# A change to a kernel

A Trainium2 kernel in Tile. Each change is traced through the code before it is run; then its result is given, and at the end why.

## The inputs

From the reference program:

~~~python
D_MODEL = 2048
BATCH = 1
SEQ = 256
DEPTH = 1
DEC_BATCH = 8
DEC_SEQ = 8
PAST_LEN = 2048
PAGE_SIZE = 128
MIX_WIDTH = D_MODEL
LRU_WIDTH = MIX_WIDTH // 2
LRU_BLOCKS = 8
LRU_BLOCK = LRU_WIDTH // LRU_BLOCKS
CONV_WIDTH = 4
LRU_C = 8.0
RWKV_WIDTH = MIX_WIDTH - LRU_WIDTH
RWKV_HEAD = 64
RWKV_HEADS = RWKV_WIDTH // RWKV_HEAD
DECAY_LORA = 64
A_LORA = 64
G_LORA = 160
SHIFT_WIDTH = 3 * RWKV_WIDTH + DECAY_LORA + A_LORA + G_LORA
P_TOTAL = 2 * LRU_WIDTH + SHIFT_WIDTH
RWKV_SPLITS = [RWKV_WIDTH, 2 * RWKV_WIDTH, 3 * RWKV_WIDTH,
               3 * RWKV_WIDTH + DECAY_LORA, 3 * RWKV_WIDTH + DECAY_LORA + A_LORA]
DECAY_SCALE = math.exp(-0.5)
N_MEM = 256
X_HEADS = 4
X_HEAD_DIM = D_MODEL // X_HEADS
D_FF = 4 * D_MODEL
LN_EPS = 1e-5
GN_EPS = 64e-5
ALPHA = (2 * DEPTH) ** 0.25
BETA = (8 * DEPTH) ** -0.25
kernel_name = "hymba_rglru_rwkv7_memxattn_step"
~~~

The reference program's inputs, by name, type and shape:

~~~text
x_prompt: float32 [1, 256, 2048]
x_sample: float32 [8, 8, 2048]
mem_prompt: float32 [1, 256, 2048]
cache_mem_k: float32 [1, 8, 256, 4, 512]
cache_mem_v: float32 [1, 8, 256, 4, 512]
state_lru_h: float32 [1, 8, 1024]
state_lru_conv: float32 [1, 8, 3, 1024]
state_rwkv_S: float32 [1, 8, 16, 64, 64]
state_rwkv_shift: float32 [1, 8, 3360]
w_in: float32 [1, 2048, 5408]
lru_conv_w: float32 [1, 4, 1024]
lru_conv_b: float32 [1, 1024]
lru_wa: float32 [1, 8, 128, 128]
lru_ba: float32 [1, 1024]
lru_wx: float32 [1, 8, 128, 128]
lru_bx: float32 [1, 1024]
lru_L: float32 [1, 1024]
rwkv_mu: float32 [1, 3360]
rwkv_w0: float32 [1, 1024]
rwkv_w_up: float32 [1, 64, 1024]
rwkv_a0: float32 [1, 1024]
rwkv_a_up: float32 [1, 64, 1024]
rwkv_g_up: float32 [1, 160, 1024]
rwkv_k_k: float32 [1, 1024]
rwkv_k_a: float32 [1, 1024]
rwkv_r_k: float32 [1, 16, 64]
rwkv_ln_w: float32 [1, 1024]
rwkv_ln_b: float32 [1, 1024]
w_out: float32 [1, 2048, 2048]
ln1_g: float32 [1, 2048]
ln1_b: float32 [1, 2048]
xa_wq: float32 [1, 2048, 2048]
xa_wk: float32 [1, 2048, 2048]
xa_wv: float32 [1, 2048, 2048]
xa_wo: float32 [1, 2048, 2048]
ln2_g: float32 [1, 2048]
ln2_b: float32 [1, 2048]
mlp_w1: float32 [1, 2048, 8192]
mlp_w2: float32 [1, 8192, 2048]
ln3_g: float32 [1, 2048]
ln3_b: float32 [1, 2048]
~~~

## The kernel

This version passes the check below. Parts that the changes do not touch are left out, as marked.

~~~python
import math
from contextlib import ExitStack
import numpy as np
import concourse.bass as bass
import concourse.tile as tile
from concourse import mybir
F32 = mybir.dt.float32
F32R = mybir.dt.float32r
AF = mybir.ActivationFunctionType
ALU = mybir.AluOpType
AX = mybir.AxisListType
PSUM = bass.MemoryType.PSUM
DRAM = bass.MemoryType.DRAM
D = 2048
NTOK = 320
NP = 256
KT = 16
HD = 64
NPAIR = 8
ALPHA = 2.0 ** 0.25
DECAY = math.exp(-0.5)
LN_EPS = 1e-5
GN_EPS = 64e-5
XSCALE = 512 ** -0.5
LRU_C = 8.0
T_CODE = [24, 25, 26]
WIN_TILES = []
# ... lines 28 to 30 left out
def _groups(n, first):
    g, m = [], 0
    while m < n:
        s = first if m == 0 else 1
        g.append((m, s))
        m += s
    return g
G_IN = _groups(len(WIN_TILES), 4)
G_SQ = _groups(16, 4)
G_V = [(0, 4), (4, 4), (8, 4), (12, 4)]
G_WO = [(0, 4), (4, 2)] + [(m, 1) for m in range(6, 16)]
C_ID, C_BO, C_ONE, C_ML, C_MU = 0, 128, 256, 384, 384 + 320
C_BM = C_MU + 256
C_MB = C_BM + 8
C_N = C_MB + 64
def _const_block():
# ... lines 47 to 49 left out
    c[:, C_BO:C_BO + 128] = (p[:, None] // 64 == p[None, :] // 64)
    c[:, C_ONE:C_ONE + 128] = 1.0
    t = np.arange(64)
    low = (t[:, None] > t[None, :]).astype(np.float32)
    same = (t[:, None] // 8 == t[None, :] // 8).astype(np.float32)
    up, upi = low.T, low.T + np.eye(64, dtype=np.float32)
    ml = np.stack([low] * 4 + [low * same], 1)
    mu = np.stack([np.stack([up, upi], 1), np.stack([up * same, upi * same], 1)], 1)
    c[:, C_ML:C_ML + 320] = np.tile(ml.reshape(64, 320), (2, 1))
    c[:, C_MU:C_MU + 256] = np.tile(mu.reshape(64, 256), (2, 1))
    c[:, C_BM:C_BM + 8] = (p[:, None] % 64 // 8 == np.arange(8)[None, :])
    off = (t[:, None] // 32 == t[None, :] // 32) & (t[:, None] // 16 > t[None, :] // 16)
    c[:, C_MB:C_MB + 64] = np.tile(off, (2, 1))
    return c
VEC = {}
_n = 0
for _name, _w in (("mu", 27), ("w0", 8), ("a0", 8), ("kk", 8), ("ka", 8), ("rk", 8), ("lnw", 8), ("lnb", 8),
                  ("cw0", 8), ("cw1", 8), ("cw2", 8), ("cw3", 8), ("cb", 8), ("ba", 8), ("bx", 8), ("lam", 8),
                  ("g1", 16), ("b1", 16), ("g2", 16), ("b2", 16), ("g3", 16), ("b3", 16),
                  ("h0", 64), ("sh", 216), ("cv", 192)):
    VEC[_name] = _n
    _n += _w
NVEC = _n
DER = {}
_n = 0
for _name, _w in (("w0h", 8), ("a0h", 8), ("ka2", 8), ("ka1", 8), ("nba", 8), ("bxh", 8), ("sp8", 8), ("nsp8", 8),
                  ("t0", 8), ("t1", 8), ("t2", 8), ("t3", 8), ("eps", 1), ("geps", 1), ("mdec", 1), ("pdec", 1)):
    DER[_name] = _n
    _n += _w
NDER = _n
NTMP = 18
NPB = 3
MARGIN = 0.3
QUEUE = 0.7
KSTEP = 0.0
class Sched:
    def __init__(self):
        self.clock = 0.0
        self.free = {"V": 0.0, "A": 0.0, "G": 0.0}
        self.tasks = []
        self.cur = None
        self.poll = lambda: None
    def account(self, e, op, a, k):
        out = a[0] if a else k["out"]
        n = 1
        for d in out.shape[1:]:
            n *= d
        if e == "T":
            m = a[1].shape[-1]
            if a[1].dtype == F32R:
                c = max(n / 2400.0, 0.107)
            else:
                c = max(m / 128 * 0.214, 4 * n / 2400.0)
                c *= 0.3 if m <= 32 else 0.75 if m <= 64 else 1.0
            self.clock += c
            if self.cur is not None:
                self.cur.t = max(self.cur.t, self.clock + 0.2)
            return
        if e == "V":
            c = 0.06 + 5.5e-3 * n if op == "reciprocal" else 0.12 + 1.06e-3 * n
        elif e == "A":
            c = 0.22 + 0.75e-3 * n
        else:
            c = 0.15 + 2.1e-3 * n
        t = self.clock if self.cur is None else max(self.clock, self.cur.t)
        end = max(self.free[e], t) + c
        self.free[e] = end
        if self.cur is not None:
            self.cur.t = end + 0.1
    def dma(self, t=2.5):
        if self.cur is not None:
            self.cur.t = max(self.clock, self.cur.t) + t
    def add(self, gen, name=None, after=0.0, eng=None):
        self.tasks.append(Task(gen, name, self.clock + after, eng is None, eng))
    def run(self, gen, name=None):
        task = Task(gen, name, self.clock)
        self.tasks.append(task)
        self.step(task)
    def alive(self, name):
        return any(t.name == name for t in self.tasks)
    def step(self, task):
        prev, self.cur = self.cur, task
        task.t = max(task.t, self.clock)
        try:
            x = next(task.gen)
            task.pe = x == PE
            task.eng = x if x in self.free else None
            if isinstance(x, float):
                task.t = max(task.t, self.clock) + x
        except StopIteration:
            self.tasks.remove(task)
        self.cur = prev
    def tick(self, budget=2.0):
        c0 = self.clock
        self.poll()
        moved = True
        while moved:
            moved = False
            for task in list(self.tasks):
                if task not in self.tasks:
                    continue
                if task.pe:
                    ok = task.t + MARGIN <= self.clock and self.clock - c0 <= budget
                else:
                    ok = task.t <= self.clock + 0.1
                    if task.eng:
                        ok = ok and self.free[task.eng] <= self.clock + QUEUE
                if ok:
                    self.step(task)
                    moved = True
    def drain(self, upto=None):
        while self.tasks and (upto is None or self.alive(upto)):
            t = min(self.tasks, key=lambda t: t.t)
            if t.pe:
                self.clock = max(self.clock, t.t)
            self.step(t)
class Task:
    def __init__(self, gen, name, t, pe=True, eng=None):
        self.gen, self.name, self.t, self.pe, self.eng = gen, name, t, pe, eng
PE = "PE"
class Eng:
    def __init__(self, eng, e, sch):
        self._x = (eng, e, sch)
    def __getattr__(self, op):
        eng, e, sch = self._x
        f = getattr(eng, op)
        def call(*a, **k):
            r = f(*a, **k)
            sch.account(e, op, a, k)
            return r
        return call
class Stream:
    def __init__(self, nc, sch, A, V, G, raw, hp, lp, srcs, ahead_load, ahead_conv):
        self.nc, self.sch, self.A, self.V, self.G = nc, sch, A, V, G
        self.raw, self.hp, self.lp = raw, hp, lp
        self.srcs = srcs
        self.al, self.ac = ahead_load, ahead_conv
        self.n_load = self.n_conv = 0
        self.r, self.c = {}, {}
        self.on_pool = lambda k: False
        self.pend = []
        sch.poll = self.poll
    def poll(self, upto=None):
        while self.pend:
            k, t, h, l, when = self.pend[0]
            if when > self.sch.clock and (upto is None or k > upto):
                return
            self.pend.pop(0)
            cur, self.sch.cur = self.sch.cur, None
            if self.on_pool(k):
                self.G.tensor_tensor(l, t, h.bitcast(F32), op=ALU.subtract)
            else:
                self.V.tensor_sub(l, t, h.bitcast(F32))
            self.sch.cur = cur
    def load(self):
        k = self.n_load
        t = self.raw.tile([128, 1024], F32, name="wraw")
        self.nc.sync.dma_start(t, self.srcs[k])
        self.r[k] = t
        self.n_load += 1
    def conv(self):
        k = self.n_conv
        t = self.r.pop(k)
        h = self.hp.tile([128, 1024], F32R, name="wh")
        l = self.lp.tile([128, 1024], F32R, name="wl")
        cur, self.sch.cur = self.sch.cur, None
        self.A.copy(h, t)
        self.sch.cur = cur
        self.pend.append((k, t, h, l, self.sch.free["A"]))
        self.c[k] = (h, l)
        self.n_conv += 1
    def get(self, i):
        while self.n_load < min(len(self.srcs), i + 1 + self.al):
            self.load()
        while self.n_conv < min(self.n_load, i + 1 + min(i, self.ac)):
            self.conv()
        self.poll(i)
        return self.c.pop(i)
def body(ctx, tc, I, O):
    nc = tc.nc
    ctx.enter_context(tc.manual_schedule())
    sch = Sched()
    V, A, G, T = (Eng(e, n, sch) for e, n in ((nc.vector, "V"), (nc.scalar, "A"), (nc.gpsimd, "G"), (nc.tensor, "T")))
    mult, add, sub, mx = ALU.mult, ALU.add, ALU.subtract, ALU.max
    cst = ctx.enter_context(tc.tile_pool(name="cst", bufs=1))
    up = ctx.enter_context(tc.tile_pool(name="units", bufs=1))
    rawp = ctx.enter_context(tc.tile_pool(name="wraw", bufs=4))
    hp = ctx.enter_context(tc.tile_pool(name="wh", bufs=3))
    lp = ctx.enter_context(tc.tile_pool(name="wl", bufs=3))
    psp = ctx.enter_context(tc.tile_pool(name="ps", bufs=8, space=PSUM))
    drp = ctx.enter_context(tc.tile_pool(name="dr", bufs=1, space=DRAM))
    def ax():
        return psp.tile([128, 512], F32, name="ps")
    K = cst.tile([128, C_N], F32, name="K")
    W = cst.tile([128, NVEC], F32, name="W")
    E = cst.tile([128, NDER], F32, name="E")
# ... lines 246 to 248 left out
    ML = K[:, C_ML:C_ML + 320].rearrange("p (c s) -> p c s", c=5)
    MU = K[:, C_MU:C_MU + 256].rearrange("p (c a t) -> p c a t", c=2, a=2)
    BM = K[:, C_BM:C_BM + 8]
    MB = K[:, C_MB:C_MB + 64]
    def vec(name, i, w=1):
        return W[:, VEC[name] + i:VEC[name] + i + w]
    def der(name, i=0, w=1):
        return E[:, DER[name] + i:DER[name] + i + w]
    sh_out = cst.tile([128, 27, 9], F32, name="sh_out")
    cv_out = cst.tile([128, 8, 9, 3], F32, name="cv_out")
    h_out = cst.tile([128, 8, 9], F32, name="h_out")
    srcs = []
    base = {}
    def reg(key, name, i0, n):
        base[key] = len(srcs)
        srcs.extend(I[name][i0 + i] for i in range(n))
    reg("w_in", "w_in", 0, 2 * len(WIN_TILES))
    reg("wk", "wk", 0, 32)
    reg("wv", "wv", 0, 24)
# ... lines 268 to 276 left out
    def mm_piece(i, p, g, act, N, ps, after=None):
# ... lines 278 to 292 left out
    def mm_group(first, g, act, N, after=None):
        ps = [ax() for _ in range(g)]
        for p in range(2 * g):
            mm_piece(first + p, p, g, act, N, ps, after)
        return ps
    def linear(name, groups, act, N, epilogue, last=None):
        pos = base[name]
        for m0, g in groups:
            ps = mm_group(pos, g, act, N, last if (m0, g) == groups[-1] else None)
            pos += 2 * g
            for i in range(g):
                epilogue(m0 + i, ps[i])
    def unit(i, n=NTOK, dt=F32R):
        return up.tile([128, 4, n], dt, tag=f"u{i}", name=f"u{i}")
    class Act:
        def __init__(self, units, n=NTOK, prod=None):
            self.H = [None] * 4
            self.L = [None] * 4
            self.units, self.n, self.prod = units, n, prod
            self.made = 0
            self.ahead = 2
        def need(self, kt):
            if self.prod is not None:
                while self.made <= min(kt, KT - 1):
                    self.prod(self.made)
                    self.made += 1
        def _get(self, kt):
            q = kt // 4
            if self.H[q] is None:
                self.H[q] = self.units[2 * q](self.n)
                self.L[q] = self.units[2 * q + 1](self.n)
            return q, kt % 4
        def h(self, kt):
            q, r = self._get(kt)
            return self.H[q][:, r, :]
        def l(self, kt):
            q, r = self._get(kt)
            return self.L[q][:, r, :]
        def __call__(self, kt):
            return self.h(kt), self.l(kt)
        def put(self, kt, raw, pool=False):
            h, l = self(kt)
            A.copy(h, raw)
            if pool:
                G.tensor_tensor(l, raw, h.bitcast(F32), op=sub)
            else:
                V.tensor_sub(l, raw, h.bitcast(F32))
    U = [lambda n, i=i: unit(i, n) for i in range(12)]
    Yraw = [unit(8 + i, dt=F32) for i in range(4)]
    def yt(m):
        return Yraw[m // 4][:, m % 4, :]
    def derive():
# ... lines 345 to 370 left out
        V.tensor_mul(t2, t2, t0)
        V.tensor_scalar(t3, lam, -1.0, 0.0, op0=mult, op1=mx)
        V.scalar_tensor_tensor(t3, t2, 2.0, t3, op0=mult, op1=add)
        V.tensor_scalar(der("sp8", 0, 8), t3, LRU_C, None, op0=mult)
        V.tensor_scalar(der("nsp8", 0, 8), t3, -LRU_C, None, op0=mult)
    mk = drp.tile([16, 128, NP], F32, name="mk")
    mv = drp.tile([128, 2, D], F32, name="mv")
    with ExitStack() as mx_ctx:
        tp = mx_ctx.enter_context(tc.tile_pool(name="tmp", bufs=NTMP))
        pp = mx_ctx.enter_context(tc.tile_pool(name="pair", bufs=NPB))
        p2 = mx_ctx.enter_context(tc.tile_pool(name="pair2", bufs=2))
        p1 = mx_ctx.enter_context(tc.tile_pool(name="one", bufs=1))
        def tmp(n=NTOK):
            return tp.tile([128, 352], F32, name="t")[:, :n]
        xr = {}
        def x_tile(kt):
            xr[kt] = t = tmp()
            nc.sync.dma_start(t, I["x"][kt // 2][:, kt % 2, :])
            if kt % 2 and st.n_load < 4:
                st.load()
            if kt == 7:
                nc.sync.dma_start(W, I["vecs"])
                nc.sync.dma_start(K, I["cst"])
        def x_prod(kt):
            while len(xr) < min(kt + 4, KT):
                x_tile(len(xr))
            X.put(kt, xr[kt], pool=kt % 2 == 1)
            if kt == 12:
                sch.add(derive(), "der", 1.0)
        X = Act(U[0:8], prod=x_prod)
        x_tile(0)
        st.load()
        code = p1.tile([128, NTOK], F32, name="code")
        sg = p1.tile([128, 2, NTOK], F32, name="sg")
        d1 = p1.tile([128, NTOK], F32, name="d1")
        nc.gpsimd.memset(d1, 0.0)
        MS = 64 * 16 + 16
        bm = [drp.tile([45 * MS], F32, name=f"bm{i}") for i in range(2)]
        bx = [drp.tile([45 * MS], F32, name=f"bx{i}") for i in range(2)]
        for i in range(2):
            nc.gpsimd.dma_start(bx[i][0:40960].rearrange("(p n) -> p n", p=128), d1)
            nc.gpsimd.dma_start(bx[i][40960:40960 + 5760].rearrange("(p n) -> p n", p=128), d1[:, :45])
        def blocks(t, h):
            return bass.AP(tensor=t.tensor, offset=t.offset + 4 * h * MS, ap=[[64, 64], [8 * MS, 5], [1, 64]])
        def diag(t):
            return bass.AP(tensor=t.tensor, offset=t.offset, ap=[[MS, 40], [64, 16], [1, 16]])
# ... lines 417 to 433 left out
        def codes(i, ps):
            z = tmp()
            yield from shifted(24 + i, ps, z)
            yield
            if i == 0:
                A.activation(code[0:64], z[0:64], AF.Tanh)
                A.copy(code[64:128], z[64:128])
            else:
                o = sg[:, i - 1, :]
                A.activation(o, z, AF.Tanh, scale=0.5)
                yield
                V.tensor_scalar(o, o, 0.5, 0.5, op0=mult, op1=add)
        def starts(ap):
            return [ap[:, 0:NP].rearrange("p (c t) -> p c t", t=64)[:, :, 0],
                    ap[:, NP:NTOK].rearrange("p (b t) -> p b t", t=8)[:, :, 0]]
        def c5(ap):
            return ap.rearrange("p (c t) -> p c t", t=64)
        HS = (slice(0, 64), slice(64, 128))
        LW = {}
        def loras(p):
            LW[p] = p2.tile([128, 128], F32, name="lw")
            nc.sync.dma_start(LW[p], I["lora"][p, :, 0])
        def mm(o, a, b, start=True, stop=True):
            T.matmul(o, a, b, start=start, stop=stop, skip_group_check=True)
        def rwkv(p, zr, zk, zv):
            while sch.alive("codes"):
                yield 0.5
            lw = LW.pop(p)
# ... lines 462 to 485 left out
            kk = k2
            V.tensor_scalar(kk, pn[:, :NTOK], 1e-24, None, op0=mx)
            yield PE
            pb = ax()
# ... lines 490 to 492 left out
            bv = pp.tile([128, NTOK], F32, name="bv")
# ... lines 494 to 501 left out
            AR = pp.tile([128, 5, 2, 64], F32, name="AR")
            BK = p1.tile([128, 5, 2, 64], F32, name="BK")
# ... lines 504 to 513 left out
            M1 = pp.tile([128, 5, 64], F32, name="M1")
# ... lines 515 to 518 left out
            PT = pp.tile([128, 12], F32, name="PT")
# ... lines 520 to 527 left out
            BT = pp.tile([128, 4, 2, 64], F32, name="BT")
# ... lines 529 to 535 left out
            VT = pp.tile([128, 4, 64], F32, name="VT")
# ... lines 537 to 543 left out
            N1 = pp.tile([128, 4, 64], F32, name="N1")
# ... lines 545 to 552 left out
            MN = pp.tile([128, 4, 2, 64], F32, name="MN")
# ... lines 554 to 557 left out
            G4 = pp.tile([128, 2, 2, 64], F32, name="G4")
            B4 = pp.tile([128, 2, 64], F32, name="B4")
            UV = pp.tile([128, 2, 64], F32, name="UV")
            p4 = []
            for i, h in enumerate(HS):
                p4.append(ax())
                mm(p4[i][:, 0:128], BK[h, 4, :, :], AR[h, 4, :, :])
                mm(p4[i][:, 128:192], BK[h, 4, :, :], ident[h, h])
                mm(p4[i][64:128, 192:256], zv[h, 256:320], ident[h, h])
            yield
            for i in range(2):
                V.tensor_mul(G4[:, i], p4[i][:, 0:128].rearrange("p (a t) -> p a t", a=2), MU[:, 1])
                A.copy(B4[:, i], p4[i][:, 128:192])
                A.copy(UV[64:128, i], p4[i][64:128, 192:256])
            while sch.alive(("rwkv", p - 2)):
                yield 1.0
            lg = p2.tile([128, 2, 128], F32, name="lg")
            nc.sync.dma_start(lg, I["lora"][p, :, 1:3])
            S0 = p2.tile([128, 8, 64], F32, name="S0")
            nc.sync.dma_start(S0, I["S0"][p])
            while "XT" not in inv:
                yield 1.0
            XT = inv["XT"]
# ... lines 581 to 584 left out
            S = None
            for c in range(4):
                pr = ax()
                for h in HS:
                    if c:
                        mm(pr[h, 0:64], AR[h, c, 0, :], S[h, :], True, False)
                    mm(pr[h, 0:64], MN[h, c, 0, :], VT[h, c, :], not c, True)
                R = p2.tile([128, 64], F32, name="R")
                V.tensor_copy(R, pr[:, 0:64])
                if c:
                    ts_ = p2.tile([128, 64], F32, name="ts")
                    G.tensor_scalar(ts_, S, PT[:, c:c + 1], None, op0=mult)
                yield PE
                for h in HS:
                    mm(pr[h, 64:128], XT[h, c, :], R[h, :])
                Uc = p2.tile([128, 64], F32, name="U")
                V.tensor_copy(Uc, pr[:, 64:128])
                yield PE
                for h in HS:
                    mm(pr[h, 128:192], BT[h, c, 0, :], Uc[h, :], True, False)
                    mm(pr[h, 128:192], BT[h, c, 1, :], VT[h, c, :], False, True)
                Sn = p2.tile([128, 64], F32, name="S")
                if c:
                    V.scalar_tensor_tensor(Sn, pr[:, 128:192], PT[:, c:c + 1], ts_, op0=mult, op1=add)
                else:
                    V.tensor_scalar(Sn, pr[:, 128:192], PT[:, 0:1], None, op0=mult)
                for h in HS:
                    q = po[h, c * 64:c * 64 + 64]
# ... lines 613 to 616 left out
                S = Sn
                yield PE
            nc.gpsimd.dma_start(O["Sp"][p], S)
            o = tmp()
            A.copy(o[:, :NP], po[:, :NP])
            while "po" not in smp:
                yield 1.0
            A.copy(o[:, NP:NTOK], smp["po"][:, 0:64])
# ... lines 625 to 648 left out
        def invert(p, M1, res):
            b = p % 2
            yield
            for h in range(2):
                nc.sync.dma_start(blocks(bm[b], h), M1[HS[h]])
            sch.dma()
            Mp = p1.tile([40, 16, 16], F32, name="Mp")
            Xp = p1.tile([40, 16, 16], F32, name="Xp")
            tt = p1.tile([40, 64], F32, name="tt")
            yield
            nc.sync.dma_start(Mp, diag(bm[b]))
            sch.dma()
            Mb = p1.tile([128, 5, 64], F32, name="Mb")
            nc.gpsimd.tensor_tensor(Mb, M1, MB[:, None, :].to_broadcast([128, 5, 64]), op=mult)
            nc.gpsimd.memset(Xp, 0.0)
            nc.gpsimd.memset(Xp.rearrange("p t s -> p (t s)")[:, 0:256:17], 1.0)
            yield
            for j in range(15):
# ... lines 667 to 671 left out
                if j % 5 == 4:
                    yield
            nc.sync.dma_start(diag(bx[b]), Xp)
            sch.dma()
            yield
            Xn = p1.tile([128, 5, 64], F32, name="Xn")
            for h in range(2):
                nc.sync.dma_start(Xn[HS[h]], blocks(bx[b], h))
            sch.dma()
            XT = p2.tile([128, 5, 64], F32, name="XT")
# ... lines 682 to 684 left out
            Q = [slice(32 * g, 32 * g + 32) for g in range(4)]
# ... lines 686 to 690 left out
            Z = p1.tile([128, 5, 32], F32, name="Z")
# ... lines 692 to 709 left out
            Z = p1.tile([128, 5, 32], F32, name="Z")
# ... lines 711 to 722 left out
        def sample(p, S0, AR, XT, G4, B4, UV, PT, res):
            lo = HS[1]
            RO = p1.tile([128, 2, 2, 64], F32, name="RO")
            ro = []
            for i, h in enumerate(HS):
                ro.append(ax())
                for b in range(8):
                    mm(ro[i][lo, b * 16:b * 16 + 16], S0[h, b, :], AR[h, 4, :, b * 8:b * 8 + 8])
# ... lines 731 to 734 left out
            yield PE
            pr = ax()
            for i, h in enumerate(HS):
                mm(pr[h, 0:64], RO[lo, i, 0, :], ident[lo, lo], True, False)
                mm(pr[h, 0:64], G4[lo, i, 0, :], UV[lo, i, :], False, True)
            R = p1.tile([128, 64], F32, name="R4")
            V.tensor_copy(R, pr[:, 0:64])
            yield PE
            for i, h in enumerate(HS):
# ... lines 744 to 747 left out
            um = [p1.tile([128, 8, 64], F32, name=f"um{i}") for i in range(2)]
# ... lines 749 to 767 left out
            G.tensor_tensor(S0, S0, PT[:, 4:12].unsqueeze(2).to_broadcast([128, 8, 64]), op=mult)
            nc.gpsimd.dma_start(O["Ss"][p], S0)
        lru = {}
        def lru_load(i):
            if i < 8:
                lru["w", i] = p2.tile([128, 2, 128], F32, name="lruw")
                nc.sync.dma_start(lru["w", i], I["lru_w"][i])
        def lru_task(i, ue):
            lw = lru.pop(("w", i))
# ... lines 777 to 785 left out
            V.scalar_tensor_tensor(xc[:, NP:NTOK].rearrange("p (b t) -> p b t", t=8), us[:, :, 3:11], vec("cw3", i),
                                   cx[:, 259:347].rearrange("p (b t) -> p b t", t=11)[:, :, 0:8], op0=mult, op1=add)
            nc.gpsimd.tensor_copy(cv_out[:, i, 0, :], ue[:, 256:259])
            nc.gpsimd.tensor_copy(cv_out[:, i, 1:9, :], us[:, :, 8:11])
            yield PE
            pa, px = ax(), ax()
# ... lines 792 to 815 left out
            t8 = p1.tile([128, 8], F32, name="t8")
# ... lines 817 to 821 left out
            V.tensor_tensor_scan(h, a, r, 0.0, op0=mult, op1=add)
            nc.gpsimd.tensor_copy(h_out[:, i, 0:1], h[:, 255:256])
            nc.gpsimd.tensor_copy(h_out[:, i, 1:9], h[:, NP:NTOK].rearrange("p (b t) -> p b t", t=8)[:, :, 7])
            while ("u", i) not in lru:
                yield 1.0
            u = lru.pop(("u", i))
# ... lines 828 to 839 left out
        def on_win(m, ps):
# ... lines 841 to 855 left out
            elif kind == "x":
# ... lines 857 to 863 left out
                sch.add(lru_task(i, ue), ("lru", i), 1.0)
            else:
                u = tmp()
                A.copy(u, ps[:, :NTOK])
# ... lines 868 to 870 left out
        def mem_prod(kt):
            t = tmp(NP)
            nc.sync.dma_start(t, I["mem"][kt // 4][:, kt % 4, :])
            Mm.put(kt, t, pool=kt % 2 == 1)
        Mm = Act(U[0:8], NP, prod=mem_prod)
        linear("w_in", G_IN, X, NTOK, on_win, lambda kt: Mm.need(kt) if kt % 4 == 3 and kt < 15 else None)
        st.on_pool = lambda k: False
        def on_k(m, ps):
            t = tmp(NP)
            A.copy(t, ps[:, :NP])
            nc.gpsimd.dma_start(mk[m], t)
            nc.gpsimd.dma_start(O["mem_k"][m], t)
        linear("wk", G_SQ, Mm, NP, on_k)
        sch.drain()
        nc.gpsimd.dma_start(O["shift"], sh_out)
        nc.gpsimd.dma_start(O["conv"], cv_out)
        nc.gpsimd.dma_start(O["lru_h"], h_out)
    def v_group(g, first, pool):
        ps = [ax() for _ in range(2)]
        for p in range(8):
            h, l = st.get(first + p)
            for j in range(2):
                kt = 2 * p + j
                wh, wl = h[:, j * 512:j * 512 + 512], l[:, j * 512:j * 512 + 512]
                for m in range(2):
                    sch.tick()
                    s = slice(m * 128, m * 128 + 128)
                    T.matmul(ps[m], Mm.h(kt)[:, s], wh, start=(kt == 0), stop=False)
                    T.matmul(ps[m], Mm.h(kt)[:, s], wl, start=False, stop=False)
                    T.matmul(ps[m], Mm.l(kt)[:, s], wh, start=False, stop=(kt == KT - 1))
        for m in range(2):
            t = pool.tile([128, 512], F32, name="av", bufs=1)
            A.copy(t, ps[m])
            nc.gpsimd.dma_start(mv[:, m, g * 512:g * 512 + 512], t)
            nc.gpsimd.dma_start(O["mem_v"][:, m, g * 512:g * 512 + 512], t)
    class Norm:
        def __init__(self, pool, gname, bname, dt):
            self.d = dt
            self.s1 = pool.tile([128, NTOK], F32, name="s1", bufs=1)
            self.s2 = pool.tile([128, NTOK], F32, name="s2", bufs=1)
            self.cb = pool.tile([128, NTOK], F32, name="cb", bufs=1)
            self.pool, self.gn, self.bn = pool, gname, bname
        def at(self, m):
            return self.d[m // 4][:, m % 4, :]
        def seen(self, m):
# ... lines 916 to 931 left out
            else:
                q = self.pool.tile([128, NTOK], F32, name="sq", bufs=2)
                A.activation(q, d, AF.Square)
                if m < KT - 1:
                    G.tensor_tensor(self.s1, self.s1, d, op=add)
                    G.tensor_tensor(self.s2, self.s2, q, op=add)
                else:
                    T.matmul(self.p1, ones, d, start=False, stop=True)
                    T.matmul(self.p2, ones, q, start=False, stop=True)
                    A.activation(der("t0"), der("eps"), AF.Sqrt)
        def add(self, m):
            sch.run(self.seen(m), self.gn if m < KT - 1 else None)
        def finish(self):
            rs = self.s2
            A.activation(self.cb, self.p1, AF.Square, scale=1.0 / D)
            V.scalar_tensor_tensor(rs, self.p2, 1.0 / D, self.cb, op0=mult, op1=sub)
            A.activation(self.s1, self.p1, AF.Copy, scale=1.0 / D)
            A.activation(rs, rs, AF.Sqrt, bias=der("eps"))
            V.reciprocal(rs, rs)
        def out(self, m, pool=False):
            d = self.at(m)
            e = G if pool else V
            e.tensor_tensor(d, d, self.s1, op=sub)
            e.tensor_tensor(d, d, self.s2, op=mult)
            A.activation(d, d, AF.Identity, scale=vec(self.gn, m), bias=vec(self.bn, m))
            return d
    def normed(nm, Xa, name):
        Xa.prod = lambda m: sch.drain((name, m))
        def make(m):
            d = nm.at(m)
            V.tensor_sub(d, d, nm.s1)
            V.tensor_mul(d, d, nm.s2)
            yield "A"
            A.activation(d, d, AF.Identity, scale=vec(nm.gn, m), bias=vec(nm.bn, m))
            A.copy(Xa.h(m), d)
            yield "G"
            G.tensor_tensor(Xa.l(m), d, Xa.h(m).bitcast(F32), op=sub)
        for m in range(KT):
            sch.add(make(m), (name, m), sch.free["V"] - sch.clock, "V")
    def dtiles():
        return [unit(8 + i, dt=F32) for i in range(4)]
    rp = ctx.enter_context(tc.tile_pool(name="runits", bufs=1, reuse_waits="tile"))
    RU = [lambda n, i=i: rp.tile([128, 4, n], F32R, tag=f"r{i}", name=f"r{i}") for i in range(8)]
    with ExitStack() as c:
        wp = c.enter_context(tc.tile_pool(name="n1", bufs=2, reuse_waits="tile"))
        sp = c.enter_context(tc.tile_pool(name="soft", bufs=1, reuse_waits="tile"))
        cp = c.enter_context(tc.tile_pool(name="cache", bufs=4, reuse_waits="tile"))
        Y = Act(RU, prod=lambda kt: Y.put(kt, yt(kt), pool=kt % 2 == 1))
        def ahead(act):
            for kt in range(KT):
                act.need(kt)
                sch.cur.t = min(sch.free["A"], sch.free["V"])
                yield
        sch.add(ahead(Y))
        for g in range(3):
            v_group(g, base["wv"] + 8 * g, sp)
        n1 = Norm(wp, "g1", "b1", dtiles())
        xres = {}
        def on_out(m, ps):
            for k in range(m, min(m + 2, KT)):
                if k not in xres:
                    xres[k] = wp.tile([128, NTOK], F32, name="rs")
                    nc.gpsimd.dma_start(xres[k], I["x"][k // 2][:, k % 2, :])
            V.scalar_tensor_tensor(n1.at(m), xres[m], ALPHA, ps[:, :NTOK], op0=mult, op1=add)
            n1.add(m)
        linear("w_out", G_SQ, Y, NTOK, on_out)
        n1.finish()
        X1 = Act(RU)
        normed(n1, X1, "x1")
        v_group(3, base["wv3"], sp)
        At = Act(U[0:8])
        At.ahead = 0
        def softmax(ps, pr):
            mxt = sp.tile([128, 8], F32, name="mx")
            sv = ps.rearrange("p (g m) -> p g m", g=2)
            V.tensor_reduce(mxt[:, 0:2], sv, axis=AX.X, op=ALU.max)
            V.tensor_scalar(mxt[:, 2:4], mxt[:, 0:2], -XSCALE, None, op0=mult)
            sch.cur.t += 0.6
            yield
            for g in range(2):
                A.activation(pr[:, g, :], sv[:, g, :], AF.Exp, scale=XSCALE, bias=mxt[:, 2 + g:3 + g],
                             accum_out=mxt[:, 4 + g:5 + g])
            yield
            V.reciprocal(mxt[:, 6:8], mxt[:, 4:6])
            for g in range(2):
                V.tensor_scalar(pr[:, g, :], pr[:, g, :], mxt[:, 6 + g:7 + g], None, op0=mult)
        def attend_prompt(h, q):
            kt_ = ring["k"][9 * h]
            ps = ax()
            for t in range(2):
                for k in range(4):
                    mm(ps[:, t * 256:t * 256 + 256], q[k][:, t * 128:t * 128 + 128], kt_[:, k, :], k == 0, k == 3)
                if t == 0:
                    yield PE
            load_k()
            yield
            while sch.alive(("attp", h - 1)):
                yield 0.5
            vt_ = ring["v"][9 * h]
            pr = sp.tile([128, 2, 256], F32, name="pr")
            yield from softmax(ps, pr)
            yield PE
            pt = ax()
            for t in range(2):
                for m in range(2):
                    T.transpose(pt[:, m * 256 + t * 128:m * 256 + t * 128 + 128], pr[:, t, m * 128:m * 128 + 128],
                                ident)
            yield
            prT = sp.tile([128, 2, 256], F32, name="prT")
            A.copy(prT, pt.rearrange("p (m t) -> p m t", m=2))
            yield PE
            for d2 in range(2):
                pa = ax()
                for dd in range(2):
                    dt_ = 2 * d2 + dd
                    for m in range(2):
                        mm(pa[:, dd * 256:dd * 256 + 256], vt_[:, m, dt_ * 128:dt_ * 128 + 128], prT[:, m, :],
                           m == 0, m == 1)
                for dd in range(2):
                    kk_ = 4 * h + 2 * d2 + dd
                    o = pa[:, dd * 256:dd * 256 + 256]
                    A.copy(At.h(kk_)[:, :NP], o)
                    V.tensor_sub(At.l(kk_)[:, :NP], o, At.h(kk_)[:, :NP].bitcast(F32))
                sch.cur.t = sch.clock
                if d2:
                    load_v()
                yield PE
        def attend_sample(h, q):
            ps = ax()
            for g2 in range(2):
                for g in range(4):
                    kc = ring["k"][9 * h + 1 + 4 * g2 + g]
                    for k in range(4):
                        mm(ps[g * 32:g * 32 + 32, g2 * 256:g2 * 256 + 256],
                           q[k][:, NP + 32 * g2:NP + 32 * g2 + 32], kc[:, k, :], k == 0, k == 3)
                    load_k()
                    yield KSTEP
                    yield PE
            while sch.alive(("atts", h - 1)):
                yield 0.5
            pr = sp.tile([128, 2, 256], F32, name="prs")
            yield from softmax(ps, pr)
            yield PE
            pt = ax()
            for g2 in range(2):
                for m in range(2):
                    T.transpose(pt[:, (g2 * 2 + m) * 128:(g2 * 2 + m) * 128 + 128], pr[:, g2, m * 128:m * 128 + 128],
                                ident)
            yield
            prT = sp.tile([128, 2, 256], F32, name="prTs")
            A.copy(prT, pt.rearrange("p (m t) -> p m t", m=2))
            yield PE
            for g2 in range(2):
                pa = ax()
                for g in range(4):
                    vc = ring["v"][9 * h + 1 + 4 * g2 + g]
                    for m in range(2):
                        mm(pa[g * 32:g * 32 + 32, :], prT[:, g2, m * 128 + g * 32:m * 128 + g * 32 + 32],
                           vc[:, m, :], m == 0, m == 1)
                    load_v()
                    yield KSTEP
                    yield PE
                av = sp.tile([128, 512], F32, name="av", bufs=1)
                A.copy(av, pa)
                yield PE
                pt = ax()
                for k in range(4):
                    T.transpose(pt[:, k * 128:k * 128 + 128], av[:, k * 128:k * 128 + 128], ident)
                yield
                v = pt.rearrange("p (k x) -> p k x", k=4)
                c0 = NP + 32 * g2
                for g in range(4):
                    hh = At.H[h][:, :, c0 + 8 * g:c0 + 8 * g + 8]
                    A.copy(hh, v[:, :, 40 * g:40 * g + 8])
                    V.tensor_sub(At.L[h][:, :, c0 + 8 * g:c0 + 8 * g + 8], v[:, :, 40 * g:40 * g + 8],
                                 hh.bitcast(F32))
                yield PE
        qs = {}
        ring = {"k": [], "v": []}
        order = [(h, b) for h in range(4) for b in range(-1, 8)]
        def load_k():
            if len(ring["k"]) < len(order):
                h, b = order[len(ring["k"])]
                t = cp.tile([128, 4, 256], F32, name="kc")
                nc.gpsimd.dma_start(t, mk[4 * h:4 * h + 4].rearrange("k p m -> p k m") if b < 0 else I["cache_k"][h, b])
                ring["k"].append(t)
        def load_v():
            if len(ring["v"]) < len(order):
                h, b = order[len(ring["v"])]
                t = cp.tile([128, 2, 512], F32, name="vc")
                nc.gpsimd.dma_start(t, mv[:, :, h * 512:h * 512 + 512] if b < 0 else I["cache_v"][h, b])
                ring["v"].append(t)
        for _ in range(4):
            load_k()
            load_v()
        def on_q(m, ps):
            h = m // 4
            q = sp.tile([128, NTOK], F32, name="q", bufs=6)
            qs.setdefault(h, []).append(q)
            A.copy(q, ps[:, :NTOK])
            if m % 4 == 3:
                At.h(4 * h)
                q = qs.pop(h)
                sch.add(attend_prompt(h, q), ("attp", h), 3.0)
                sch.add(attend_sample(h, q), ("atts", h), 4.0)
        linear("wq", G_SQ, X1, NTOK, on_q)
        def at_need(kt):
            if kt == 12:
                sch.drain()
        At.prod = at_need
        def residual(nm, pool, Xa, m, ps):
            t = pool.tile([128, NTOK], F32, name="rs")
            V.scalar_tensor_tensor(t, Xa.h(m).bitcast(F32), ALPHA, ps, op0=mult, op1=add)
            V.scalar_tensor_tensor(nm.at(m), Xa.l(m).bitcast(F32), ALPHA, t, op0=mult, op1=add)
            nm.add(m)
        n2 = Norm(wp, "g2", "b2", dtiles())
        def on_wo(m, ps):
            residual(n2, wp, X1, m, ps[:, :NTOK])
        ps = [ax() for _ in range(6)]
        for i0, n in ((0, 6), (8, 3), (6, 2), (11, 1)):
            m0, g = G_WO[i0 // 8]
            for p in range(n):
                mm_piece(base["wo", i0] + p, i0 % 8 + p, g, At, NTOK, ps[m0:m0 + g])
        for m in range(6):
            on_wo(m, ps[m])
        base["wo"] = base["wo", 12]
        linear("wo", G_WO[2:], At, NTOK, on_wo)
        n2.finish()
        X2 = Act(RU)
        normed(n2, X2, "x2")
    with ExitStack() as c:
        hb = c.enter_context(tc.tile_pool(name="hid", bufs=1, reuse_waits="tile"))
        wp = c.enter_context(tc.tile_pool(name="n3", bufs=2, reuse_waits="tile"))
        HU = [lambda n, i=i: hb.tile([128, 4, n], F32R, name=f"h{i}") for i in range(8)]
        n3 = None
        for ch in range(4):
            H = Act(U[0:8] if ch % 2 == 0 else HU)
            def hidden(m, ps):
                r = wp.tile([128, NTOK], F32, name="r1", bufs=4)
                A.activation(r, ps[:, :NTOK], AF.Relu)
                yield "G"
                G.tensor_tensor(r, r, r, op=mult)
                yield "A"
                A.copy(H.h(m), r)
                yield "V"
                V.tensor_sub(H.l(m), r, H.h(m).bitcast(F32))
            def on_1(m, ps):
                sch.run(hidden(m, ps), ("h", m))
            H.prod = lambda kt: sch.drain(("h", kt))
            H.ahead = 0
            def on_2(m, ps):
                a = n3.at(m)
                p = ps[:, :NTOK]
                if ch == 0:
                    t = wp.tile([128, NTOK], F32, name="rs")
                    V.scalar_tensor_tensor(t, X2.h(m).bitcast(F32), ALPHA, p, op0=mult, op1=add)
                    V.scalar_tensor_tensor(a, X2.l(m).bitcast(F32), ALPHA, t, op0=mult, op1=add)
                else:
                    V.tensor_add(a, a, p)
                if ch == 3:
                    n3.add(m)
# ... lines 1193 to 1197 left out
        for m in range(KT):
            nc.sync.dma_start(O["y"][m], n3.out(m, pool=m % 8 in (1, 4, 6)))
def _pieces(w, groups):
    out = []
    for m0, g in groups:
        s = w[:, m0 * 128:(m0 + g) * 128].reshape(2 * g, 8 // g, 128, g * 128)
        out.append(s.transpose(0, 2, 1, 3).reshape(2 * g, 128, 1024))
    return np.concatenate(out, 0)
def _cols(v):
    return np.ascontiguousarray(v.reshape(-1, 128).T)
def _layout(a):
# ... lines 1209 to 1218 left out
    tiles = {"x": 0, "g": 1024, "r": base, "k": base + 1024, "v": base + 2048}
    cols = [codes[:, i * 128:i * 128 + 128] if k == "c" else w[:, tiles[k] + i * 128:tiles[k] + i * 128 + 128]
            for k, i in WIN_TILES]
    r["w_in"] = _pieces(np.concatenate(cols, 1), G_IN)
# ... lines 1223 to 1239 left out
    ck = a["cache_mem_k"][0].reshape(8, 256, 4, 4, 128)
    r["cache_k"] = ck.transpose(2, 0, 4, 3, 1)
    cv = a["cache_mem_v"][0].reshape(8, 2, 128, 4, 512)
    r["cache_v"] = cv.transpose(3, 0, 2, 1, 4)
    mu = np.zeros((27 * 128,), f)
    mu[:3360] = a["rwkv_mu"][0]
# ... lines 1246 to 1248 left out
    def put(name, x):
        v[:, VEC[name]:VEC[name] + x.shape[1]] = x
    put("mu", _cols(mu))
    for n, s in (("w0", "rwkv_w0"), ("a0", "rwkv_a0"), ("kk", "rwkv_k_k"), ("ka", "rwkv_k_a"), ("lnw", "rwkv_ln_w"),
                 ("lnb", "rwkv_ln_b"), ("cb", "lru_conv_b"), ("ba", "lru_ba"), ("bx", "lru_bx"), ("lam", "lru_L"),
                 ("g1", "ln1_g"), ("b1", "ln1_b"), ("g2", "ln2_g"), ("b2", "ln2_b"), ("g3", "ln3_g"),
                 ("b3", "ln3_b")):
        put(n, _cols(a[s][0]))
# ... lines 1257 to 1265 left out
_OUTS = {"y": (16, 128, NTOK), "mem_k": (16, 128, NP), "mem_v": (128, 2, D), "lru_h": (128, 8, 9),
         "conv": (128, 8, 9, 3), "Sp": (8, 128, 64), "Ss": (8, 128, 8, 64), "shift": (128, 27, 9)}
def _unlayout(o):
    y = o["y"].reshape(D, NTOK).T
    yp = y[:NP].reshape(1, NP, D)
    ys = y[NP:].reshape(8, 8, D)
    mk = o["mem_k"].reshape(D, NP).T.reshape(1, 1, NP, 4, 512)
    mv = o["mem_v"].transpose(1, 0, 2).reshape(1, 1, NP, 4, 512)
    h = o["lru_h"].transpose(2, 1, 0).reshape(9, 1024)
    cv = o["conv"].transpose(2, 3, 1, 0).reshape(9, 3, 1024)
    Sp = o["Sp"].reshape(16, 64, 64).transpose(0, 2, 1).reshape(1, 1, 16, 64, 64)
    Ss = o["Ss"].reshape(16, 64, 8, 64).transpose(2, 0, 3, 1).reshape(1, 8, 16, 64, 64)
    sh = o["shift"].transpose(2, 1, 0).reshape(9, 27 * 128)[:, :3360]
    out = (yp, ys, mk, mv, h[None, :1], cv[None, :1], Sp, sh[None, :1], h[None, 1:], cv[None, 1:], Ss, sh[None, 1:])
    return tuple(np.ascontiguousarray(x, dtype=np.float32) for x in out)
def kernel(**inputs):
    import concourse.bacc as _bacc
    from concourse.bass_utils import run_bass_kernel_spmd as _run
    arrays = _layout({k: np.asarray(v) for k, v in inputs.items()})
    nc = _bacc.Bacc("TRN2", target_bir_lowering=False, num_devices=1)
    I = {k: nc.dram_tensor("in_" + k, x.shape, mybir.dt.from_np(x.dtype), kind="ExternalInput").ap()
         for k, x in arrays.items()}
    O = {k: nc.dram_tensor("out_" + k, s, F32, kind="ExternalOutput").ap() for k, s in _OUTS.items()}
    with tile.TileContext(nc) as tc, ExitStack() as ctx:
        body(ctx, tc, I, O)
    r = _run(nc, [{"in_" + k: x for k, x in arrays.items()}], core_ids=[0])
    return _unlayout({k: r.results[0]["out_" + k] for k in _OUTS})
~~~

## The check

Each version is built for the chip and then run in the instruction-level simulator with its race detector on. The run must end, and the outputs must be finite and agree with the reference within bounds. A version can fail by a data race, a semaphore race, a deadlock, NaN or inf, wrong values, a read of memory that it has not written, or a refusal by the build. The simulator fills memory that was never written with NaN and refuses most reads of bytes that still belong to an earlier tile. Tile gives a tile its slot at its first write; tiles of one tag take their slots in the order in which the code first writes them, while other ready work may be reordered; a deadlock over slots is found when the kernel is built.

## Change 1, to the kernel above

~~~diff
--- before.py
+++ after.py
@@ -81,7 +81,7 @@
 NPB = 3
 MARGIN = 0.3
 QUEUE = 0.7
-KSTEP = 0.0
+NKV = 8
 class Sched:
     def __init__(self):
         self.clock = 0.0
@@ -975,7 +975,7 @@
     with ExitStack() as c:
         wp = c.enter_context(tc.tile_pool(name="n1", bufs=2, reuse_waits="tile"))
         sp = c.enter_context(tc.tile_pool(name="soft", bufs=1, reuse_waits="tile"))
-        cp = c.enter_context(tc.tile_pool(name="cache", bufs=4, reuse_waits="tile"))
+        cp = c.enter_context(tc.tile_pool(name="cache", bufs=NKV, reuse_waits="tile"))
         Y = Act(RU, prod=lambda kt: Y.put(kt, yt(kt), pool=kt % 2 == 1))
         def ahead(act):
             for kt in range(KT):
@@ -985,6 +985,28 @@
         sch.add(ahead(Y))
         for g in range(3):
             v_group(g, base["wv"] + 8 * g, sp)
+        ring, spent = [], set()
+        order = [(h, w, b) for h in range(4) for w in "kv" for b in range(-1, 8)]
+        def fill(upto):
+            while len(ring) < min(upto, len(order)) and (len(ring) < NKV or len(ring) - NKV in spent):
+                h, w, b = order[len(ring)]
+                t = cp.tile([128, 1024], F32, name="kv")
+                if w == "k":
+                    src = mk[4 * h:4 * h + 4].rearrange("k p m -> p k m") if b < 0 else I["cache_k"][h, b]
+                    t = t.rearrange("p (k m) -> p k m", k=4)
+                else:
+                    src = mv[:, :, h * 512:h * 512 + 512] if b < 0 else I["cache_v"][h, b]
+                    t = t.rearrange("p (m d) -> p m d", m=2)
+                nc.sync.dma_start(t, src)
+                ring.append(t)
+        def release(h, w, b0=-1, b1=-1):
+            spent.update(range(18 * h + 9 * w + 1 + b0, 18 * h + 9 * w + 2 + b1))
+            fill(len(order))
+        def prefetch():
+            for n in range(NKV):
+                fill(n + 1)
+                yield 8.0
+        sch.add(prefetch(), None, 4.0)
         n1 = Norm(wp, "g1", "b1", dtiles())
         xres = {}
         def on_out(m, ps):
@@ -1001,8 +1023,8 @@
         v_group(3, base["wv3"], sp)
         At = Act(U[0:8])
         At.ahead = 0
-        def softmax(ps, pr):
-            mxt = sp.tile([128, 8], F32, name="mx")
+        def softmax(ps, pr, nm):
+            mxt = sp.tile([128, 8], F32, name=nm)
             sv = ps.rearrange("p (g m) -> p g m", g=2)
             V.tensor_reduce(mxt[:, 0:2], sv, axis=AX.X, op=ALU.max)
             V.tensor_scalar(mxt[:, 2:4], mxt[:, 0:2], -XSCALE, None, op0=mult)
@@ -1016,20 +1038,20 @@
             for g in range(2):
                 V.tensor_scalar(pr[:, g, :], pr[:, g, :], mxt[:, 6 + g:7 + g], None, op0=mult)
         def attend_prompt(h, q):
-            kt_ = ring["k"][9 * h]
+            kt_ = ring[18 * h]
             ps = ax()
             for t in range(2):
                 for k in range(4):
                     mm(ps[:, t * 256:t * 256 + 256], q[k][:, t * 128:t * 128 + 128], kt_[:, k, :], k == 0, k == 3)
                 if t == 0:
                     yield PE
-            load_k()
+            release(h, 0)
             yield
             while sch.alive(("attp", h - 1)):
                 yield 0.5
-            vt_ = ring["v"][9 * h]
+            vt_ = ring[18 * h + 9]
             pr = sp.tile([128, 2, 256], F32, name="pr")
-            yield from softmax(ps, pr)
+            yield from softmax(ps, pr, "mxp")
             yield PE
             pt = ax()
             for t in range(2):
@@ -1054,23 +1076,22 @@
                     V.tensor_sub(At.l(kk_)[:, :NP], o, At.h(kk_)[:, :NP].bitcast(F32))
                 sch.cur.t = sch.clock
                 if d2:
-                    load_v()
+                    release(h, 1)
                 yield PE
         def attend_sample(h, q):
             ps = ax()
             for g2 in range(2):
-                for g in range(4):
-                    kc = ring["k"][9 * h + 1 + 4 * g2 + g]
-                    for k in range(4):
+                kc = ring[18 * h + 1 + 4 * g2:]
+                for k in range(4):
+                    for g in range(4):
                         mm(ps[g * 32:g * 32 + 32, g2 * 256:g2 * 256 + 256],
-                           q[k][:, NP + 32 * g2:NP + 32 * g2 + 32], kc[:, k, :], k == 0, k == 3)
-                    load_k()
-                    yield KSTEP
-                    yield PE
+                           q[k][:, NP + 32 * g2:NP + 32 * g2 + 32], kc[g][:, k, :], k == 0, k == 3)
+                release(h, 0, 4 * g2, 4 * g2 + 3)
+                yield PE
             while sch.alive(("atts", h - 1)):
                 yield 0.5
             pr = sp.tile([128, 2, 256], F32, name="prs")
-            yield from softmax(ps, pr)
+            yield from softmax(ps, pr, "mxs")
             yield PE
             pt = ax()
             for g2 in range(2):
@@ -1083,14 +1104,12 @@
             yield PE
             for g2 in range(2):
                 pa = ax()
-                for g in range(4):
-                    vc = ring["v"][9 * h + 1 + 4 * g2 + g]
-                    for m in range(2):
+                vc = ring[18 * h + 10 + 4 * g2:]
+                for m in range(2):
+                    for g in range(4):
                         mm(pa[g * 32:g * 32 + 32, :], prT[:, g2, m * 128 + g * 32:m * 128 + g * 32 + 32],
-                           vc[:, m, :], m == 0, m == 1)
-                    load_v()
-                    yield KSTEP
-                    yield PE
+                           vc[g][:, m, :], m == 0, m == 1)
+                release(h, 1, 4 * g2, 4 * g2 + 3)
                 av = sp.tile([128, 512], F32, name="av", bufs=1)
                 A.copy(av, pa)
                 yield PE
@@ -1107,23 +1126,6 @@
                                  hh.bitcast(F32))
                 yield PE
         qs = {}
-        ring = {"k": [], "v": []}
-        order = [(h, b) for h in range(4) for b in range(-1, 8)]
-        def load_k():
-            if len(ring["k"]) < len(order):
-                h, b = order[len(ring["k"])]
-                t = cp.tile([128, 4, 256], F32, name="kc")
-                nc.gpsimd.dma_start(t, mk[4 * h:4 * h + 4].rearrange("k p m -> p k m") if b < 0 else I["cache_k"][h, b])
-                ring["k"].append(t)
-        def load_v():
-            if len(ring["v"]) < len(order):
-                h, b = order[len(ring["v"])]
-                t = cp.tile([128, 2, 512], F32, name="vc")
-                nc.gpsimd.dma_start(t, mv[:, :, h * 512:h * 512 + 512] if b < 0 else I["cache_v"][h, b])
-                ring["v"].append(t)
-        for _ in range(4):
-            load_k()
-            load_v()
         def on_q(m, ps):
             h = m // 4
             q = sp.tile([128, NTOK], F32, name="q", bufs=6)
~~~

### Trace

**Step 1. Hunks in order.**
- `KSTEP` becomes `NKV = 8`.
- Pool `cp`: `bufs=4` becomes `NKV`.
- New `ring`, `spent`, `order`, `fill`, `release` and `prefetch`. One tag `kv` of [128,1024] F32 replaces `kc` and `vc`. Loads move from `nc.gpsimd` to `nc.sync`, and the first eight now come during `w_out`.
- `softmax` gets a tile name: `mxp` or `mxs` replaces `mx`.
- `attend_prompt`: indices 18h and 18h+9; `release` replaces `load_k`/`load_v`.
- `attend_sample`: contraction index outermost, group `g` inner; four PE yields per half become one (score) or a later one (value).
- Old rings and initial loads removed.

**Step 2. Names and space.** Both printed uses of `KSTEP` are gone, as are all calls of `load_k` and `load_v`. Old space was 4×4096 + 4×4096 = 32768 bytes per partition; new is 8×4096 = 32768. The extra softmax tile holds 32 bytes before padding. No space question remains.

**Step 3. Index arithmetic.** `order` has 4×2×9 = 72 entries: 18h + 9w + (b+1). `release(h, 0)` marks `range(18h, 18h+1)`. `release(h, 0, 0, 3)` marks 18h+1..18h+4; with 4, 7 it marks 18h+5..18h+8. `release(h, 1, ...)` marks 18h+10..13, then 14..17. The reads `ring[18*h+1+4*g2:]` and `ring[18*h+10+4*g2:]` match. A k view is [128,4,256] and a v view [128,2,512], matching `cache_k[h,b]`, `cache_v[h,b]`, `mk` and `mv` slices. The last load, 71, needs 63 = 54+9 spent, the prompt value of head 3.

**Step 4. Can a slot be asked for while its holder still has later readers?** `fill` loads n only if n−8 is in `spent`, and it goes in sequence, so n−9 and older are spent too. `release` stands after the last matmul on each tile. Hence at most eight tiles have future readers, and every slot wait looks back to instructions already emitted. Under `manual_schedule` the emission order is the engine order, so putting these waits on `nc.sync` among weight loads may stall weights but closes no cycle.

**Step 5. Is the content written before it is read?** `prefetch` covers indices 0..7: the `mk` block and seven cached k blocks. `mk` was written in `on_k`, long before. The first `mv` read is index 9, after `release` of 1, hence after `v_group(3)`. All four `mv` column blocks are emitted by then. Both are DRAM pool tiles, whose read-after-write dependence Tile makes even with different issuing queues. The Trainium skill's DMA page says two DMAs through one engine are not ordered, so the semaphore matters; Tile supplies it.

**Step 6. Are the eight there at the first attention?** `prefetch` starts at clock +4 and yields 8.0, so the eighth load is near +60. `w_out` takes 16×16×3 matmuls at 320/2400 = 0.133 µs, about 102 µs; `v_group(3)` adds 20 and the first `wq` group 25. Index 7 exists well before `on_q` at m = 3.

**Step 7. Can a list index run past the end in head 0?** `ring[9]` is read by the prompt, and needs 1 spent, which only the sample does. Let S be the time of `sch.add`. Prompt is eligible at S+3.3, sample at S+4.3. Prompt step one: four matmuls at 4·256/2400 = 0.427, so clock S+5.0. The same pass reaches sample: 1.71 is within the 2.0 budget. It uses 1..4 and marks them; 16 × 0.128 = 2.05 µs. Next tick, prompt is first in the list: it finishes the scores, marks 0, and `fill` loads 8..12. Then sample takes 5..8, present, and loads 13..16. The prompt's next step finds `ring[9]`.

Sample value half 0 needs 10..13, present. Half 1 needs 14..17; 17 needs 9, marked in the prompt's `d2` = 1 step. The prompt's softmax leads, and sample must first do its own softmax, the half-0 values, `av`, four transposes and copies. Prompt's release comes near S+20, sample half 1 several µs later.

**Step 8. Later heads.** Prompt 1 reads 18, needing 10 spent; sample 1 reads 19..22, needing 11..14. By the estimates above 10..13 are spent near S+20 to S+23 and 14 some microseconds after. `on_q` at m = 7 comes after 4×6.4 µs of projection plus some 17 µs of interleaved attention, about S+43. Head 2 and 3 repeat with offset 18. For head 3, the `wo` pieces give about 29 µs before `at_need(12)` calls `drain`, which takes the least `t`; the prompt is ahead there too. The frequency of ticks lies in `mm_piece`, which is left out, so this margin is an estimate, not a proof. A missed index would be a Python failure while building.

**Step 9. Interleaved accumulation in one bank.** Now k = 0 opens four groups, g = 0..3, before any closes. Each writes partitions 32g..32g+31, M = 32. The Trainium skill's PSUM page states that `first_mm` clears the bank only on the quadrants written, and that groups in different quadrants are independent. So k = 1..3 accumulate properly. For `g2` = 1 the start clears bits on columns 0..255 also, but those sums are closed and data stay. Value matmuls fill all 512 columns with m outermost, same argument. All four use the full 128 contraction rows, so they differ in column tile only; the same page allows different column tiles in one bank at once.

**Step 10. PSUM slots.** During `wo`, six result banks plus one each for prompt and sample make 8. In sample, `A.copy(av, pa)` is emitted before the next `pt` is written; in prompt, each `pa` is read in its own step. Sample's holding times should shrink. `n2` sums begin after the drain. The count fits if head 2 is finished, as step 8 estimates.

**Step 11. Softmax tiles and shared buffers.** `mxp` and `pr` follow the wait on `("attp", h - 1)`; `mxs` and `prs` that on `("atts", h - 1)`. Splitting `mx` lets the two interleaved softmaxes keep separate maxima and sums. `q` with six slots: m = 6 reuses head 0's first tile, whose last reader is near S+11, before m = 6 at S+19 or later.

**Step 12. Weighing.** No wrong value, unordered access or slot cycle was found. The riskiest access is `ring[18 * h + 9]` together with `kc[g]` at index 18h+8, each dependent on the other task's release. The order in the task list and the `t` values give it, and `len(ring) - NKV in spent` protects the slots. The forecast is a pass, with the remaining doubt on the unseen tick spacing.

Verdict before the run: it passes the check (chance of passing: 85 in 100).

### Result

The version passed the check.

## Why change 1 passed

A near version deadlocked:

~~~text
DeadlockException: Deadlock detected!
Tile mx_10333 (needed by I-10334, InstTensorReduce from kernel.py::177) is waiting for a slot of tag 'mx' (without tag= or offset=, a tile's tag is its name) of pool 'soft' (bufs=1); all of that tag's slots are held by mx_10323.
Tile kv_10420 (needed by I-10421, InstDMACopy from kernel.py::1120) is waiting for a slot of tag 'kv' (without tag= or offset=, a tile's tag is its name) of pool 'cache' (bufs=8); all of that tag's slots are held by kv_10290, kv_10292, kv_10294, kv_10296, kv_10314, kv_10316, kv_10318, kv_10320.
If the tiles on a line above must be live at the same time, raise bufs= for their tag or give some of them another tag.
[cut]
~~~

From that version to this one (the hunks that bear on the fault; 2 others are left out):

~~~diff
--- before.py
+++ after.py
@@ -1002,6 +1024,6 @@
         At = Act(U[0:8])
         At.ahead = 0
-        def softmax(ps, pr):
-            mxt = sp.tile([128, 8], F32, name="mx")
+        def softmax(ps, pr, nm):
+            mxt = sp.tile([128, 8], F32, name=nm)
             sv = ps.rearrange("p (g m) -> p g m", g=2)
             V.tensor_reduce(mxt[:, 0:2], sv, axis=AX.X, op=ALU.max)
@@ -1030,5 +1052,5 @@
             vt_ = ring[18 * h + 9]
             pr = sp.tile([128, 2, 256], F32, name="pr")
-            yield from softmax(ps, pr)
+            yield from softmax(ps, pr, "mxp")
             yield PE
             pt = ax()
@@ -1070,5 +1092,5 @@
                 yield 0.5
             pr = sp.tile([128, 2, 256], F32, name="prs")
-            yield from softmax(ps, pr)
+            yield from softmax(ps, pr, "mxs")
             yield PE
             pt = ax()
~~~

The weakest place is the pair of softmaxes that now interleave. `attend_prompt` and `attend_sample` both pass through `softmax`, which yields between the reduce that first writes `mxt` and the `V.reciprocal` and `V.tensor_scalar` that last use it.

Rule, from the message and the stated Tile behaviour: with `bufs=1`, a second tile of a tag gets its slot only when the first is released. If, under `manual_schedule`, its first write is emitted on Vector ahead of the first tile's remaining Vector instructions, neither proceeds.

The near version had `name="mx"` for both. There `InstTensorReduce` I-10334 waited for the slot held by mx_10323. The changed lines `name=nm`, `"mxp"` and `"mxs"` give each task its own slot. The `attp` and `atts` waits keep successive heads apart within each tag.

The waiting kv_10420 is likely a consequence: readers queued behind the stuck softmax would hold the eight slots. The guard `len(ring) - NKV in spent` is printed only for the passing version. The two hunks left out, which by the line numbers seem to move the ring, are in the same diff, and the renaming was not run without them.

The original kernel shared `mx` too. Its sample task yielded `KSTEP` and `PE` after each of eight caches, which likely kept its softmax behind the prompt's; this change removes that spacing.

The trace in hindsight. The forecast was right. Step 11 meets the deciding lines but credits them only with "separate maxima and sums"; it does not say that a shared single slot would stop the build. Step 12 ranks the ring indices as riskiest instead, so the real risk is only partly closed. Recounted: 72 loads, 63 = 54 + 9, 4 + 7×8 = 60, 1.71 and 2.05 µs, and 32768 bytes all hold. Step 8 rests on `mm_piece`, which is left out; the times in steps 6, 7 and 11 are estimates, and the bank count in step 10 leans on step 8. The pass settles that no ring index was missing during the build and that these slots close no cycle. It settles nothing about a chip, which was not run.

To carry over. When a change removes yields that spaced two tasks sharing a helper under `manual_schedule`, check each `bufs=1` tag in it: if the helper yields between a tile's first write and last read, the tasks need separate tags or slots, or a wait that keeps them apart.
